# A change to a kernel

A Trainium2 kernel in Tile for eight cores. Each change is traced through the code before it is run; then its result is given, and at the end why.

## The inputs

From the reference program:

~~~python
D_MODEL = 1024
BATCH = 1
SEQ = 256
DEPTH = 2
D_MIX = D_MODEL
CONV_CH = D_MIX // 2
SGU_CH = D_MIX - CONV_CH
CONV_GROUPS = 8
SGU_HEADS = 4
SGU_HEAD_DIM = SGU_CH // SGU_HEADS
CONV_WIDTH = 31
CHUNK = 128
D_IN = 2 * CONV_CH + 2 * SGU_CH
D_FF = 2816
N_EXPERTS = 8
TOP_K = 2
N_DENSE = (DEPTH + 1) // 2
N_MOE = DEPTH // 2
EPS = 1e-6
kernel_name = "hybrid_conv_gmlp_moe_block"
_drawn_inputs = setup_float32
def setup_float32(seed: int = 0) -> dict:
    key = jax.random.key(0)
    ks = jax.random.split(key, 24)
    nrm = lambda k, shp, s: jax.random.normal(k, shp, jnp.float32) * s
    L = DEPTH
    return {
        "x": nrm(ks[0], (BATCH, SEQ, D_MODEL), 1.0),
        "norm_mix": 1.0 + nrm(ks[1], (L, D_MODEL), 0.05),
        "w_in": nrm(ks[2], (L, D_MODEL, D_IN), D_MODEL ** -0.5),
        "conv_w": nrm(ks[3], (L, CONV_WIDTH, 1, CONV_CH), CONV_WIDTH ** -0.5),
        "conv_b": nrm(ks[4], (L, CONV_CH), 0.02),
        "conv_ng": 1.0 + nrm(ks[5], (L, CONV_CH), 0.05),
        "conv_nb": nrm(ks[6], (L, CONV_CH), 0.02),
        "sgu_ng": 1.0 + nrm(ks[7], (L, SGU_CH), 0.05),
        "sgu_nb": nrm(ks[8], (L, SGU_CH), 0.02),
        "sgu_w": nrm(ks[9], (L, SGU_HEADS, CHUNK, CHUNK), CHUNK ** -0.5),
        "sgu_b": 1.0 + nrm(ks[10], (L, SGU_HEADS, CHUNK), 0.1),
        "w_out": nrm(ks[11], (L, D_MIX, D_MODEL), D_MIX ** -0.5),
        "norm_ffn": 1.0 + nrm(ks[12], (L, D_MODEL), 0.05),
        "ffn_wg": nrm(ks[13], (N_DENSE, D_MODEL, D_FF), D_MODEL ** -0.5),
        "ffn_wu": nrm(ks[14], (N_DENSE, D_MODEL, D_FF), D_MODEL ** -0.5),
        "ffn_wd": nrm(ks[15], (N_DENSE, D_FF, D_MODEL), D_FF ** -0.5),
        "moe_router": nrm(ks[16], (N_MOE, D_MODEL, N_EXPERTS), D_MODEL ** -0.5),
        "moe_wg": nrm(ks[17], (N_MOE, N_EXPERTS, D_MODEL, D_FF), D_MODEL ** -0.5),
        "moe_wu": nrm(ks[18], (N_MOE, N_EXPERTS, D_MODEL, D_FF), D_MODEL ** -0.5),
        "moe_wd": nrm(ks[19], (N_MOE, N_EXPERTS, D_FF, D_MODEL), D_FF ** -0.5),
        "norm_final": 1.0 + nrm(ks[20], (D_MODEL,), 0.05),
    }
def setup_float32(seed=0):
    import zlib
    import numpy as np
    out = dict(_drawn_inputs(seed))
    spreads = {}
    factors = {'conv_nb': 3.632, 'sgu_nb': 3.929}
    for name, (base, spread) in spreads.items():
        noise = np.random.default_rng([zlib.crc32(name.encode()), seed]).standard_normal(out[name].shape)
        drawn = base * np.exp(spread * noise) if base else spread * noise
        out[name] = __import__('jax').numpy.asarray(drawn.astype(out[name].dtype))
    for name, factor in factors.items():
        out[name] = (out[name] * factor).astype(out[name].dtype)
    return out
def setup_inputs():
    return {k: jnp.asarray(v).astype(jnp.bfloat16) for k, v in setup_float32(0).items()}
~~~

## The kernel

This version passes the check below. Parts that the changes do not touch are left out, as marked.

~~~python
import numpy as np
import concourse.bass as bass
from concourse import mybir
from concourse.masks import make_identity, make_upper_triangular
BF = mybir.dt.bfloat16
F32 = mybir.dt.float32
I32 = mybir.dt.int32
U32 = mybir.dt.uint32
AF = mybir.ActivationFunctionType
OP = mybir.AluOpType
G = [list(range(8))]
EPS = 1e-6
def input_shard_spec():
    c = ("core_a", "core_b", "hbm")
    p = ("core_a", "core_b")
    return {
        "conv_w": (None, None, None, c),
        "conv_b": (None, c),
        "conv_ng": (None, c),
        "conv_nb": (None, c),
        "sgu_ng": (None, c),
        "sgu_nb": (None, c),
# ... lines 23 to 31 left out
def kernel(tc, ins, outs):
    nc = tc.nc
    E = mybir.EngineType
    with tc.manual_schedule(engines={E.PE, E.Activation, E.DVE, E.SP}):
        _body(tc, ins, outs)
def _body(tc, ins, outs):
    nc = tc.nc
    sy, ac, ve, pe, gp = nc.sync, nc.scalar, nc.vector, nc.tensor, nc.gpsimd
    with tc.sbuf_pool(name="const", bufs=1) as cp, tc.sbuf_pool(name="wk", bufs=1) as wk, \
            tc.sbuf_pool(name="wt", bufs=1) as wt, tc.psum_pool(name="ps", bufs=4) as pp, tc.psum_pool(name="pg", bufs=1) as gpool:
        def ps(dt=F32):
            n = 512 if dt == F32 else 1024
            return pp.tile([128, n], dt, name="b")
        gbk = [gpool.tile([128, 512], F32, name=f"g{j}") for j in range(4)]
        gps = [gbk[j // 2][:, (j % 2) * 256:(j % 2) * 256 + 256] for j in range(8)]
        xin = wk.tile([128, 2, 1024], BF, name="xin", tag="A")
        for c in range(2):
            sy.dma_start(out=xin[:, c, :], in_=ins["x"][0][c * 128:(c + 1) * 128, :])
        pid = sy.partition_id()
        win, wou = [], []
        def gate(d, after):
            tc.add_manual_dep(d.ins, after.ins.name, mybir.DependencyInfo(mybir.DependencyClass.Sync, mybir.DependencyReason.DATA), reason="pace")
        def load_win(l, after=None):
            src = ins["w_in"][l].rearrange("(k p) e -> p k e", p=128)
            w = wt.tile([128, 8, 320], BF, name=f"win{l}", tag="win")
            win.append(w)
            oth = (pid // 2) * 2 + (1 - pid % 2)
            for lo, col in ((128, pid * 64 + 512), (0, pid * 64), (64, pid * 64 + 1024), (192, pid * 64 + 1536), (256, oth * 64 + 1536)):
                d = sy.dma_start(out=w[:, :, lo:lo + 64], in_=src[:, :, bass.ds(col, 64)])
                if after is not None:
                    gate(d, after)
                    after = None
        def load_wou(l, after=None):
            wo = wt.tile([128, 1024], BF, name=f"wou{l}", tag="wou")
            wou.append(wo)
            d = sy.dma_start(out=wo[0:64, :], in_=ins["w_out"][l][bass.ds(pid * 64, 64), :])
            if after is not None:
                gate(d, after)
            sy.dma_start(out=wo[64:128, :], in_=ins["w_out"][l][bass.ds(pid * 64 + 512, 64), :])
        load_win(0)
        pv = wk.tile([64, 128], BF, name="pv", tag="nsq")
        ve.memset(pv[:], 0.0)
        pw = wk.tile([64, 128], BF, name="pw", tag="nh0")
        ve.memset(pw[:], 0.0)
        dmy = cp.tile([128, 8], F32, name="dmy")
        ve.memset(dmy[:], 1.0)
        epst = cp.tile([128, 1], F32, name="epst")
        ve.memset(epst[:], EPS)
        cwv = ins["conv_w"][:].rearrange("l j o c -> l j (o c)")
        pn = wk.tile([16, 128], BF, name="pn", tag="mcs")
        ac.dma_start(out=pn[:], in_=ins["norm_mix"][:].rearrange("l (k p) -> (l k) p", p=128))
        ac.dma_start(out=pv[32:63, 0:64], in_=cwv[0])
        ac.dma_start(out=pv[32:47, 64:128], in_=cwv[0, 16:31])
        ac.dma_start(out=pv[16:18, 0:64], in_=ins["conv_b"][:])
        sgw = wk.tile([128, 2, 128], BF, name="sgw")
        sgb = wk.tile([1, 2, 128], BF, name="sgb")
        snb = wk.tile([128, 2, 64], BF, name="snb")
        xow = [wk.tile([32, 512], BF, name=f"xow{x}", tag=f"pay{x}") for x in range(2)]
        rtr = wk.tile([8, 128, 8], BF, name="rtr", tag="ag1A")
        sy.dma_start(out=sgw[:], in_=ins["sgu_w"][:, 0].rearrange("l t s -> t l s"))
        sy.dma_start(out=sgb[:], in_=ins["sgu_b"][:, 0].rearrange("(o l) t -> o l t", o=1))
        sy.dma_start(out=snb[:], in_=ins["sgu_nb"][:].rearrange("(o l) d -> o l d", o=1).broadcast_to([128, 2, 64]))
        sy.dma_start(out=pw[24:26, 0:64], in_=ins["conv_ng"][:])
        sy.dma_start(out=pw[26:28, 0:64], in_=ins["conv_nb"][:])
        sy.dma_start(out=pw[24:26, 64:128], in_=ins["sgu_ng"][:])
        sy.dma_start(out=pw[32:63, 0:64], in_=cwv[1])
        sy.dma_start(out=pw[32:47, 64:128], in_=cwv[1, 16:31])
        sy.dma_start(out=pw[0:16, :], in_=ins["norm_ffn"][:].rearrange("l (k p) -> (l k) p", p=128))
        sy.dma_start(out=pw[16:24, :], in_=ins["norm_final"][:].rearrange("(k p) -> k p", p=128))
        load_wou(0)
        for x in range(2):
            sy.dma_start(out=xow[x][:], in_=ins["x"][0][bass.ds(pid * 32, 32), x * 512:(x + 1) * 512])
        sy.dma_start(out=rtr[:], in_=ins["moe_router"][0].rearrange("(k p) e -> k p e", p=128))
        wg0 = wt.tile([128, 8, 352], BF, name="wg0", tag="wg0")
        wu0 = wt.tile([128, 8, 352], BF, name="wu0", tag="wu0")
        wd0 = wt.tile([128, 3, 1024], BF, name="wd0", tag="wd0")
        sy.dma_start(out=wg0[:], in_=ins["ffn_wg"][0].rearrange("(k p) f -> p k f", p=128))
        sy.dma_start(out=wu0[:], in_=ins["ffn_wu"][0].rearrange("(k p) f -> p k f", p=128))
        sy.dma_start(out=wd0[:, 0:2, :], in_=ins["ffn_wd"][0][0:256].rearrange("(k p) f -> p k f", p=128))
        sy.dma_start(out=wd0[0:96, 2, :], in_=ins["ffn_wd"][0][256:352])
        mwg, mwu, mwd = [], [], [[], []]
        for e in range(2):
            mwg.append(wt.tile([128, 8, 1408], BF, name=f"mwg{e}"))
            mwu.append(wt.tile([128, 8, 1408], BF, name=f"mwu{e}"))
        for q in range(4):
            mwd[0].append(wt.tile([128, 3, 1024], BF, name=f"mwd0_{q}"))
        idn = cp.tile([128, 128], BF, name="idn")
        make_identity(nc, idn[:])
        one = cp.tile([128, 128], BF, name="one")
        gp.memset(one[:], 1.0)
        idf = cp.tile([128, 128], F32, name="idf")
        make_identity(nc, idf[:])
        onef = cp.tile([128, 128], F32, name="onef")
        gp.memset(onef[:], 1.0)
        cpad = wk.tile([128, 286], BF, name="cpad")
        gp.memset(cpad[:], 0.0)
        cen = cp.tile([128, 64], F32, name="cen")
# ... lines 129 to 132 left out
        o64 = cp.tile([64, 64], BF, name="o64")
        gp.memset(o64[:], 1.0 / 64)
        om = cp.tile([128, 128], BF, name="om")
        gp.memset(om[:], 1.0 / 1024)
        upi = cp.tile([128, 128], BF, name="upi")
        make_upper_triangular(nc, upi[:], 1.0, diag=True)
        ups = cp.tile([128, 128], BF, name="ups")
        make_upper_triangular(nc, ups[:], 1.0, diag=False)
        iot = cp.tile([128, 256], BF, name="iot")
        gp.iota(iot[:], pattern=[[1, 256]], base=0, channel_multiplier=0, allow_small_or_imprecise_dtypes=True)
        io8 = cp.tile([32, 8], F32, name="io8")
        gp.iota(io8[:], pattern=[[1, 8]], base=0, channel_multiplier=0, allow_small_or_imprecise_dtypes=True)
        cnti = cp.tile([1, 4], I32, name="cnti")
        def table(f):
            ac.activation(dmy[:, 0:1], dmy[:, 1:2], f)
        def warm(n, bank=0):
            for _ in range(n):
                pe.matmul(gps[bank].rearrange("p (a b) -> p a b", a=2), lhsT=idn[:],
                          rhs=idn[:].unsqueeze(1).broadcast_to([128, 2, 128]), start=True, stop=True)
# ... lines 152 to 162 left out
        def feed(t, after=None):
            first = True
            while moe_q and t >= moe_q[0][0]:
                cost, dst, src = moe_q.pop(0)
                t -= cost
                if isinstance(dst, tuple):
                    e, q, c = dst
                    if e == 1 and q // 3 >= len(mwd[1]):
                        mwd[1].append(wt.tile([128, 3, 1024], BF, name=f"mwd1_{q // 3}", tag=("wg0", "wu0", "wd0", "mwd1_3")[q // 3]))
                    dst = mwd[e][q // 3][:, q % 3, c[0]:c[1]]
                d = sy.dma_start(out=dst, in_=src)
                if after is not None and first:
                    gate(d, after)
                first = False
        def evac(i, out, in_):
            if i % 2 == 0:
                return ve.tensor_copy(out, in_)
            return ac.copy(out, in_)
        def a2a(send, name):
            tg = {"a": "recv0", "c": "recv1", "e": "recv0", "z": "recv1"}[name]
            recv = [wk.tile([128, 8, 128], BF, name=f"recv{name}{x}", tag=f"{tg}{x}") for x in "AB"]
            with tc.collective(replica_groups=G, shared_outs=[r[:] for r in recv], sems=2, stream=name) as cc:
                inc = [cc.remote_dma_broadcast_einops(recv[x][:], send[x][:], remote_sem=cc.sems[x], rearrange="R p S f -> S p R f") for x in range(2)]
                for x in range(2):
                    cc.wait_inc(cc.sems[x], inc[x], acquire=[recv[x][:]])
            return recv
        def allgather(mine, name, kmajor=False):
            tg = {"b": "ag0", "d": "ag1"}[name]
            al = [wk.tile([128, 8, 128], BF, name=f"ag{name}{x}", tag=f"{tg}{x}") for x in "AB"]
# ... lines 192 to 202 left out
        def residual(xold):
            p = [ps(), ps()]
            for x in range(2):
                pe.matmul(p[x][:, 0:128], lhsT=idf[:], rhs=xold[:, x * 128:(x + 1) * 128], start=True, stop=False)
            return p
        def sum_norm(recv, p, g, name, want):
            sq = wk.tile([128, 256], BF, name="sq" + name, tag="nsq")
            xg = wk.tile([128, 8, 32], F32, name="xg" + name, tag="nxg")
# ... lines 211 to 219 left out
            rs = wk.tile([128, 32], F32, name="rs" + name, tag="nrs")
            ac.activation(rs[:], pm[:, 0:32], AF.Abs_reciprocal_sqrt, bias=epst[:])
            h = [wk.tile([128, 128], want, name=f"h{name}{x}", tag=f"nh{x}") for x in range(2)]
# ... lines 223 to 225 left out
            def save():
                xn = wk.tile([128, 256], F32, name="x" + name, tag="xn" + str(int(name) % 2))
                for x in range(2):
                    ve.tensor_copy(xn[:, x * 128:(x + 1) * 128], p[x][:, 0:128])
                return xn
            return save, h
        last = [None]
        def send_tile(name):
            send = [wk.tile([128, 8, 128], BF, name=f"send{name}{x}", tag=f"send{x}") for x in range(2)]
            return send, [t[:].rearrange("p s (k t) -> p k s t", t=32) for t in send]
        def bank(j, i):
            return gps[2 * j + i]
        def evac_bank(j, sv):
            last[0] = evac(j, sv[j // 2][:, 2 * (j % 2):2 * (j % 2) + 2], gbk[j][:].rearrange("p (i s t) -> p i s t", i=2, t=32))
        def mixer(l, hT, hC, R=None, r0=None):
# ... lines 241 to 243 left out
            def mm_g(k):
                pe.matmul(pg[0:64, 0:256], lhsT=w[:, k, 128:192], rhs=hT(k), start=(k == 0), stop=(k == 7))
            def mm_au(k):
                pe.matmul(pau[:, 0:256], lhsT=w[:, k, 0:128], rhs=hT(k), start=(k == 0), stop=(k == 7))
            def mm_v(k, n):
                pe.matmul(pvs[n][:, 0:128], lhsT=hC(k, n), rhs=w[:, k, 192:320], start=(k == 0), stop=(k == 7))
            th = wk.tile([64, 256], F32, name=f"th{l}", tag="mA")
            vg = wk.tile([128, 2, 128], F32, name=f"vg{l}", tag="mB")
            if R is not None:
# ... lines 253 to 258 left out
                pgR = wk.tile([64, 256], F32, name="pgR", tag="mD")
# ... lines 260 to 263 left out
                consts1(0)
# ... lines 265 to 282 left out
            ug = wk.tile([128, 256], F32, name=f"ug{l}", tag="mC")
            if R is not None:
                th2 = wk.tile([64, 256], F32, name="th2", tag="mD")
# ... lines 286 to 290 left out
            else:
# ... lines 292 to 298 left out
            if R is not None:
                post_conv()
            st = wk.tile([128, 2, 6], F32, name=f"st{l}", tag="mst")
            mv = wk.tile([128, 2, 2], F32, name=f"mv{l}", tag="mmv")
            rv = wk.tile([128, 2], F32, name=f"rv{l}", tag="mrv")
            vh = wk.tile([128, 2, 64], BF, name=f"vh{l}", tag="mvh")
# ... lines 305 to 309 left out
            for n in range(2):
                ve.tensor_scalar(out=vh[:, n, :], in0=vg[:, n, 0:64], scalar1=mv[:, n, 0:1], scalar2=rv[:, n:n + 1], op0=OP.subtract, op1=OP.mult)
            psp = ps()
            yT = wk.tile([128, 256], BF, name=f"yT{l}", tag="myT")
            sq = wk.tile([64, 256], BF, name=f"csq{l}", tag="mcs")
            ac.activation(sq[:], pc[0:64, 0:256], AF.Square, bias=bc[l][:])
# ... lines 316 to 320 left out
            rc = wk.tile([64, 256], F32, name=f"rc{l}", tag="mA")
            ac.activation(rc[:], pvv[0:64, 0:256], AF.Abs_reciprocal_sqrt, bias=epst[0:64, :])
            t2 = wk.tile([128, 2, 128], F32, name=f"t2{l}", tag="mB")
# ... lines 324 to 327 left out
            tt = wk.tile([64, 256], F32, name=f"tt{l}", tag="mD")
# ... lines 329 to 337 left out
        table(AF.Abs_reciprocal_sqrt)
        warm(4)
        ssq = wk.tile([128, 2], F32, name="ssq")
        junk = wk.tile([128, 2, 1024], BF, name="junk", tag="B")
        for c in range(2):
            ac.activation(junk[:, c, :], xin[:, c, :], AF.Square, accum_out=ssq[:, c:c + 1])
        r0 = wk.tile([128, 2], F32, name="r0")
        ac.activation(r0[:], ssq[:], AF.Abs_reciprocal_sqrt, bias=epst[:], scale=1.0 / 1024)
        table(AF.Gelu)
        par = cp.tile([128, 64], F32, name="par")
        par2 = cp.tile([128, 64], F32, name="par2")
        gffn = [par2[:, 0:8], par2[:, 8:16]]
        gfin = par2[:, 16:24]
        hT0 = wk.tile([128, 8, 256], BF, name="hT0", tag="C")
        parn = cp.tile([128, 16], F32, name="parn")
        gmix = [parn[:, 0:8], parn[:, 8:16]]
# ... lines 354 to 356 left out
        for c in range(2):
            p = ps(BF)
            for k in range(8):
                pe.transpose(p[:, k * 128:(k + 1) * 128], xin[:, c, k * 128:(k + 1) * 128], idn[:])
            if c == 0:
                ppv = gps[2].bitcast(BF)
                pe.transpose(ppv[:, 0:64], pv[:], idn[0:64, 0:64])
            ve.tensor_tensor(out=hT0[:, :, c * 128:(c + 1) * 128], in0=p[:].rearrange("p (k t) -> p k t", k=8),
                             in1=gmix[0].unsqueeze(2).broadcast_to([128, 8, 128]), op=OP.mult)
        ve.tensor_copy(par[:], ppv[:, 0:64])
        dg = wk.tile([128, 2, 128], F32, name="dg", tag="nxg")
        for n in range(2):
            ve.tensor_scalar(out=dg[:, n, :], in0=idn[:], scalar1=r0[:, n:n + 1], scalar2=None, op0=OP.mult)
        warm(4)
        cw = [cp.tile([128, 16, 64], BF, name=f"cw{l}") for l in range(2)]
        bc = [cp.tile([64, 1], F32, name=f"bc{l}") for l in range(2)]
        wsT = [cp.tile([128, 128], BF, name=f"wsT{l}") for l in range(2)]
        Bt = [cp.tile([128, 128], F32, name=f"Bt{l}") for l in range(2)]
        def build_cw(l):
            eng = gp
            eng.tensor_tensor(out=cw[l][:], in0=cen[:].unsqueeze(1).broadcast_to([128, 16, 64]),
                              in1=(par, par2)[l][:, 32:48].unsqueeze(2).broadcast_to([128, 16, 64]), op=OP.mult)
        def consts0(l):
            cb = cp.tile([64, 1], BF, name=f"cbb{l}")
            ve.tensor_copy(cb[:], par[0:64, 16 + l:17 + l])
            pb = gps[7]
            pe.matmul(pb[0:64, 0:1], lhsT=o64[:], rhs=cb[:], start=True, stop=True)
            ve.tensor_tensor(out=bc[l][:], in0=par[0:64, 16 + l:17 + l], in1=pb[0:64, 0:1], op=OP.subtract)
        def consts1(l):
            pt = gps[2].bitcast(BF)
            pe.transpose(pt[:, 0:128], sgw[:, l, :], idn[:])
            ve.tensor_tensor(out=wsT[l][:], in0=pt[:, 0:128], in1=upi[:], op=OP.mult)
        def consts2(l):
            pB = gps[3]
            pe.matmul(pB[64:128, 0:128], lhsT=snb[:, l, :], rhs=wsT[l][:], start=True, stop=False)
            pe.matmul(pB[64:128, 0:128], lhsT=one[0:1, 0:64], rhs=sgb[0:1, l, :], start=False, stop=True)
            ve.tensor_copy(Bt[l][64:128, :], pB[64:128, 0:128])
        consts0(0)
        build_cw(0)
        Rb = wk.tile([128, 256], F32, name="Rb", tag="xn1")
        def bcast_r():
            pR = gps[4]
            for n in range(2):
                pe.matmul(pR[:, n * 128:(n + 1) * 128], lhsT=onef[:], rhs=dg[:, n, :], start=True, stop=True)
            return pR
        def post_conv():
            consts2(0)
            ppw = gps[6].bitcast(BF)
            pe.transpose(ppw[:, 0:64], pw[:], idn[0:64, 0:64])
            ve.tensor_copy(par2[:], ppw[:, 0:64])
# ... lines 407 to 412 left out
        xT = wk.tile([128, 256], F32, name="xT0", tag="xn0")
        ve.tensor_copy(xT[:], pxo[:, 0:256])
        rtf = cp.tile([128, 8, 8], F32, name="rtf")
# ... lines 416 to 430 left out
        consts1(1)
        consts2(1)
        warm(12)
        act = wk.tile([128, 3, 256], BF, name="act0")
        kk = [128, 128, 96]
        def gu(f, pq, k0, k1):
            m = kk[f]
            for u, wsrc in enumerate((wg0, wu0)):
                for k in range(k0, k1):
                    pe.matmul(pq[u][0:m, 0:256], lhsT=wsrc[:, k, f * 128:f * 128 + m], rhs=a1[k // 4][:, k % 4], start=(k == 0), stop=(k == 7))
        def glu(f, pq):
            m = kk[f]
            sg = wk.tile([128, 256], F32, name=f"sg{f}", tag=f"sgm{f}")
            ac.activation(sg[0:m, :], pq[0][0:m, 0:256], AF.Silu)
            ve.tensor_tensor(out=act[0:m, f, :], in0=sg[0:m, :], in1=pq[1][0:m, 0:256], op=OP.mult)
# ... lines 446 to 454 left out
        send, sv = send_tile("f")
        def down(j, i, q):
            k = 2 * j + i
            pe.matmul(bank(j, i), lhsT=wd0[0:kk[q], q, k * 128:(k + 1) * 128], rhs=act[0:kk[q], q, :], start=(q == 0), stop=(q == 2))
# ... lines 459 to 487 left out
        h3b = wk.tile([128, 256], BF, name="h3b")
# ... lines 489 to 493 left out
        pth = ps(BF)
        for k in range(8):
            pe.transpose(pth[0:32, k * 128:(k + 1) * 128], h3b[:, k * 32:(k + 1) * 32], idn[:])
        pay = [wk.tile([32, 512], BF, name=f"pay{x}", tag=f"pay{x}") for x in range(2)]
        lg = wk.tile([32, 8], F32, name="lg")
        ve.tensor_copy(lg[:], pl[0:32, 0:8])
        m8 = wk.tile([32, 8], F32, name="m8")
        ve.max(m8[:], lg[:])
        dl = wk.tile([32, 4], F32, name="dl")
        ve.tensor_tensor(out=dl[:, 0:1], in0=m8[:, 1:2], in1=m8[:, 0:1], op=OP.subtract)
        ac.activation(dl[:, 1:2], dl[:, 0:1], AF.Tanh, scale=0.5)
        ac.copy(pay[0][:], pth[0:32, 0:512])
        ac.copy(pay[1][:], pth[0:32, 512:1024])
        i8 = wk.tile([32, 8], U32, name="i8")
        ve.max_index(i8[:], m8[:], lg[:])
        ve.tensor_copy(dl[:, 2:4], i8[:, 0:2])
        oh = wk.tile([32, 4, 8], F32, name="oh")
        for q in range(2):
            ve.tensor_scalar(out=oh[:, q, :], in0=io8[:], scalar1=dl[:, 2 + q:3 + q], scalar2=0.5, op0=OP.is_equal, op1=OP.mult)
        ve.tensor_tensor(out=oh[:, 2, :], in0=oh[:, 0, :], in1=oh[:, 1, :], op=OP.add)
        ve.tensor_tensor(out=oh[:, 3, :], in0=oh[:, 1, :], in1=oh[:, 0, :], op=OP.subtract)
        gd = wk.tile([32, 8], BF, name="gd")
        ig = ve.scalar_tensor_tensor(out=gd[:], in0=oh[:, 3, :], scalar=dl[:, 1:2], in1=oh[:, 2, :], op0=OP.mult, op1=OP.add)
        x3 = sv3()
        hall = [wk.tile([128, 2, 512], BF, name=f"hall{x}", tag=f"ag1{x}") for x in "AB"]
        gall = wk.tile([128, 2, 8], BF, name="gall")
# ... lines 520 to 527 left out
        warm(20)
        vpid = ve.partition_id()
        gt = wk.tile([128, 2, 2], F32, name="gt")
        ve.tensor_copy(gt[:], gall[:, :, bass.ds((vpid // 2) * 2, 2)])
        mb = wk.tile([128, 2, 2], BF, name="mb")
        ve.tensor_scalar(out=mb[:], in0=gt[:], scalar1=0.0, scalar2=None, op0=OP.is_gt)
        mf = wk.tile([128, 2, 2], F32, name="mf")
        ve.tensor_scalar(out=mf[:], in0=gt[:], scalar1=0.0, scalar2=None, op0=OP.is_gt)
        pk = ps()
# ... lines 537 to 542 left out
        po = wk.tile([128, 6], F32, name="po")
        ve.tensor_copy(po[:], pk[:, 0:6])
        cnt = wk.tile([1, 4], I32, name="cnt")
        ve.tensor_scalar(out=cnt[0:1, 0:2], in0=po[0:1, 4:6], scalar1=64.0, scalar2=None, op0=OP.max)
        P = wk.tile([128, 2, 2, 256], BF, name="P", tag="send0")
        PG = wk.tile([128, 2, 2, 256], BF, name="PG", tag="send1")
        for e in range(2):
            for c in range(2):
                ve.tensor_scalar(out=P[:, c, e, :], in0=iot[:], scalar1=po[:, 2 * c + e:2 * c + e + 1], scalar2=mf[:, c, e:e + 1], op0=OP.is_equal, op1=OP.mult)
        n2 = wk.tile([1, 2], F32, name="n2")
        ve.tensor_scalar(out=n2[:], in0=po[0:1, 4:6], scalar1=128.5, scalar2=255.0, op0=OP.is_gt, op1=OP.mult)
        ve.tensor_scalar(out=cnt[0:1, 2:4], in0=n2[:], scalar1=1.0, scalar2=None, op0=OP.add)
        nE = {}
        def load_n(e):
            for eng in (pe, ac, ve):
                rg = eng.value_load(cnt[0:1, e:e + 1], min_val=64, max_val=256)
                eng.move_shape([eng.shape_register(e)], [[(1, rg)]])
                nE[(eng, e)] = eng.shape_register(e)
        def load_b2():
            for e in range(2):
                rg = pe.value_load(cnt[0:1, 2 + e:3 + e], min_val=1, max_val=256)
                pe.move_shape([pe.shape_register(4 + e)], [[(1, rg)]])
                nE[("b2", e)] = pe.shape_register(4 + e)
        load_n(0)
        hse = [wk.tile([128, 8, 256], BF, name="hs0", tag="A"), wk.tile([128, 8, 256], BF, name="hs1", tag="B")]
        sgt = []
        for i in range(3):
            t = wk.tile([128, 256], F32, name=f"sgm{i}", tag=f"sgm{i}")
            gp.memset(t[:], 0.0)
            sgt.append(t)
        ys = [[wk.tile([128, 1024], BF, name=f"ys{e}{x}", tag=("ag0", "recv0")[e] + x) for x in "AB"] for e in range(2)]
        def dyn_copy(i, e, out, in_):
            if i % 2 == 0:
                ve.tensor_copy(out.shape_from_register(nE[(ve, e)]), in_.shape_from_register(nE[(ve, e)]))
            else:
                ac.activation(out.shape_from_register(nE[(ac, e)]), in_.shape_from_register(nE[(ac, e)]), AF.Copy)
        def gather(e):
            r = nE[(pe, e)]
            for j in range(4):
                p = ps()
                for i in range(2):
                    k = 2 * j + i
                    for c in range(2):
                        pe.matmul(p[:, i * 256:(i + 1) * 256].shape_from_register(r), lhsT=hall[k // 4][:, c, (k % 4) * 128:(k % 4) * 128 + 128],
                                  rhs=P[:, c, e, :].shape_from_register(r), start=(c == 0), stop=(c == 1))
                for i in range(2):
                    dyn_copy(i, e, hse[e][:, 2 * j + i, :], p[:, i * 256:(i + 1) * 256])
        aTs = [wk.tile([128, 11, 256], BF, name=f"aT{e}", tag="C" if e == 0 else "Cx") for e in range(1)]
        def gate_up(e, f, aT):
            r = nE[(pe, e)]
            p = [gps[2 * (f % 4)], gps[2 * (f % 4) + 1]]
            for u, wsrc in enumerate((mwg[e], mwu[e])):
                for k in range(8):
                    pe.matmul(p[u].shape_from_register(r), lhsT=wsrc[:, k, f * 128:(f + 1) * 128],
                              rhs=hse[e][:, k, :].shape_from_register(r), start=(k == 0), stop=(k == 7))
            sg = sgt[f % 3]
            ac.activation(sg[:].shape_from_register(nE[(ac, e)]), p[0].shape_from_register(nE[(ac, e)]), AF.Silu)
            ve.tensor_tensor(out=aT[:, f, :], in0=sg[:], in1=p[1], op=OP.mult)
        Gm = wk.tile([128, 2, 2, 256], BF, name="Gm")
        def build_pg():
            for e in range(2):
                for c in range(2):
                    ve.tensor_scalar(out=PG[:, c, e, :], in0=P[:, c, e, :], scalar1=gt[:, c, e:e + 1], scalar2=None, op0=OP.mult)
        def build_g():
            for e in range(2):
                p = ps(BF)
                for b in range(2):
                    for c in range(2):
                        pe.transpose(p[:, b * 256 + c * 128:b * 256 + c * 128 + 128], PG[:, c, e, b * 128:(b + 1) * 128], idn[:])
                for b in range(2):
                    evac(b, Gm[:, e, b, :].rearrange("p (q c) -> p c q", c=2), p[:, b * 256:(b + 1) * 256].rearrange("p (c q) -> p c q", c=2))
        def down_e(e, aT):
            r = nE[(pe, e)]
            yd = wk.tile([128, 8, 256], BF, name=f"yd{e}", tag="A" if e == 0 else "B")
            for j in range(4):
                for i in range(2):
                    k = 2 * j + i
                    for f in range(11):
                        pe.matmul(bank(j, i).shape_from_register(r), lhsT=mwd[e][f // 3][:, f % 3, k * 128:(k + 1) * 128],
                                  rhs=aT[:, f, :].shape_from_register(r), start=(f == 0), stop=(f == 10))
                evac(j, yd[:, 2 * j:2 * j + 2, :], gbk[j][:].rearrange("p (i t) -> p i t", i=2))
            return yd
        def slotmajor(e, b, yd):
            p = ps(BF)
            for k in range(8):
                pe.transpose(p[:, k * 128:(k + 1) * 128], yd[:, k, b * 128:(b + 1) * 128], idn[:])
            ve.tensor_copy(ys[e][b][:, 0:512], p[:, 0:512])
            ac.copy(ys[e][b][:, 512:1024], p[:, 512:1024])
        def comb(e, b, j, i, first, last):
            k = 2 * j + i
            o, q = bank(j, i), Gm[:, e, b, :]
            if b == 1:
                o = o.shape_from_register(nE[("b2", e)])
                q = q.shape_from_register(nE[("b2", e)])
            pe.matmul(o, lhsT=ys[e][b][:, k * 128:(k + 1) * 128], rhs=q, start=first, stop=last)
        gather(0)
        aT = aTs[0]
# ... lines 640 to 647 left out
        yd0 = down_e(0, aT)
        aT = wk.tile([128, 11, 256], BF, name="aT1", tag="C")
        for f in range(11):
            gate_up(1, f, aT)
            if f == 1:
                slotmajor(0, 0, yd0)
            if f == 3:
                slotmajor(0, 1, yd0)
        yd1 = down_e(1, aT)
        load_b2()
        send, sv = send_tile("z")
        for j in range(4):
            comb(0, 0, j, 0, True, False)
            comb(0, 1, j, 0, False, False)
        slotmajor(1, 0, yd1)
        slotmajor(1, 1, yd1)
        for j in range(4):
            comb(1, 0, j, 0, False, False)
            comb(1, 1, j, 0, False, True)
            comb(0, 0, j, 1, True, False)
            comb(0, 1, j, 1, False, False)
            comb(1, 0, j, 1, False, False)
            comb(1, 1, j, 1, False, True)
            evac_bank(j, sv)
# ... lines 672 to 676 left out
        fin = [wk.tile([32, 512], BF, name=f"fin{x}", tag=f"pay{x}") for x in range(2)]
        fall = [wk.tile([128, 2, 512], BF, name=f"fall{x}", tag=f"ag0{x}") for x in "AB"]
# ... lines 679 to 690 left out
~~~

## The check

Each version is built for the chip and then run in the instruction-level simulator with its race detector on. The run must end, and the outputs must be finite and agree with the reference within bounds. A version can fail by a data race, a semaphore race, a deadlock, NaN or inf, wrong values, a read of memory that it has not written, or a refusal by the build. The simulator fills memory that was never written with NaN and refuses most reads of bytes that still belong to an earlier tile. Tile gives a tile its slot at its first write; tiles of one tag take their slots in the order in which the code first writes them, while other ready work may be reordered; a deadlock over slots is found when the kernel is built. The race detector takes semaphore waits and drains, with what follows from them, as order. Queue order serves between TensorE's matmuls and transposes, except in the row-tile case below; on another engine it does not order a compute instruction's write after an earlier compute instruction's read, whatever the distance. It also counts as data races, when nothing orders them, two engines on one PSUM bank and 32-partition quadrant, reads included; two matmuls from different row tiles of one tiling mode into one bank and quadrant; and two Pool instructions in which different Q7 cores both read or both write the same 16 partitions, the cores being counted from each operand's start partition. A wait on an engine's compute instruction covers its earlier compute instructions. Most reads of SBUF or PSUM bytes last written under another tensor's name are refused, padding included.

## Change 1, to the kernel above

~~~diff
--- before.py
+++ after.py
@@ -48,6 +48,8 @@
         for c in range(2):
             sy.dma_start(out=xin[:, c, :], in_=ins["x"][0][c * 128:(c + 1) * 128, :])
         pid = sy.partition_id()
+        vpid = ve.partition_id()
+        voff = (vpid % 2) * 64
         win, wou = [], []
         def gate(d, after):
             tc.add_manual_dep(d.ins, after.ins.name, mybir.DependencyInfo(mybir.DependencyClass.Sync, mybir.DependencyReason.DATA), reason="pace")
@@ -55,9 +57,8 @@
             src = ins["w_in"][l].rearrange("(k p) e -> p k e", p=128)
             w = wt.tile([128, 8, 320], BF, name=f"win{l}", tag="win")
             win.append(w)
-            oth = (pid // 2) * 2 + (1 - pid % 2)
-            for lo, col in ((128, pid * 64 + 512), (0, pid * 64), (64, pid * 64 + 1024), (192, pid * 64 + 1536), (256, oth * 64 + 1536)):
-                d = sy.dma_start(out=w[:, :, lo:lo + 64], in_=src[:, :, bass.ds(col, 64)])
+            for lo, col, m in ((128, pid * 64 + 512, 64), (0, pid * 64, 64), (64, pid * 64 + 1024, 64), (192, (pid // 2) * 128 + 1536, 128)):
+                d = sy.dma_start(out=w[:, :, lo:lo + m], in_=src[:, :, bass.ds(col, m)])
                 if after is not None:
                     gate(d, after)
                     after = None
@@ -80,6 +81,7 @@
         cwv = ins["conv_w"][:].rearrange("l j o c -> l j (o c)")
         pn = wk.tile([16, 128], BF, name="pn", tag="mcs")
         ac.dma_start(out=pn[:], in_=ins["norm_mix"][:].rearrange("l (k p) -> (l k) p", p=128))
+        ac.activation(dmy[:, 0:1], dmy[:, 1:2], AF.Abs_reciprocal_sqrt)
         ac.dma_start(out=pv[32:63, 0:64], in_=cwv[0])
         ac.dma_start(out=pv[32:47, 64:128], in_=cwv[0, 16:31])
         ac.dma_start(out=pv[16:18, 0:64], in_=ins["conv_b"][:])
@@ -88,25 +90,27 @@
         snb = wk.tile([128, 2, 64], BF, name="snb")
         xow = [wk.tile([32, 512], BF, name=f"xow{x}", tag=f"pay{x}") for x in range(2)]
         rtr = wk.tile([8, 128, 8], BF, name="rtr", tag="ag1A")
+        wg0 = wt.tile([128, 8, 352], BF, name="wg0", tag="wg0")
+        wu0 = wt.tile([128, 8, 352], BF, name="wu0", tag="wu0")
+        wd0 = wt.tile([128, 3, 1024], BF, name="wd0", tag="wd0")
         sy.dma_start(out=sgw[:], in_=ins["sgu_w"][:, 0].rearrange("l t s -> t l s"))
         sy.dma_start(out=sgb[:], in_=ins["sgu_b"][:, 0].rearrange("(o l) t -> o l t", o=1))
         sy.dma_start(out=snb[:], in_=ins["sgu_nb"][:].rearrange("(o l) d -> o l d", o=1).broadcast_to([128, 2, 64]))
+        load_wou(0)
+        sy.dma_start(out=wg0[:, 0:4], in_=ins["ffn_wg"][0][0:512].rearrange("(k p) f -> p k f", p=128))
         sy.dma_start(out=pw[24:26, 0:64], in_=ins["conv_ng"][:])
         sy.dma_start(out=pw[26:28, 0:64], in_=ins["conv_nb"][:])
+        sy.dma_start(out=wg0[:, 4:8], in_=ins["ffn_wg"][0][512:1024].rearrange("(k p) f -> p k f", p=128))
         sy.dma_start(out=pw[24:26, 64:128], in_=ins["sgu_ng"][:])
         sy.dma_start(out=pw[32:63, 0:64], in_=cwv[1])
+        sy.dma_start(out=wu0[:, 0:4], in_=ins["ffn_wu"][0][0:512].rearrange("(k p) f -> p k f", p=128))
         sy.dma_start(out=pw[32:47, 64:128], in_=cwv[1, 16:31])
         sy.dma_start(out=pw[0:16, :], in_=ins["norm_ffn"][:].rearrange("l (k p) -> (l k) p", p=128))
         sy.dma_start(out=pw[16:24, :], in_=ins["norm_final"][:].rearrange("(k p) -> k p", p=128))
-        load_wou(0)
+        sy.dma_start(out=wu0[:, 4:8], in_=ins["ffn_wu"][0][512:1024].rearrange("(k p) f -> p k f", p=128))
         for x in range(2):
             sy.dma_start(out=xow[x][:], in_=ins["x"][0][bass.ds(pid * 32, 32), x * 512:(x + 1) * 512])
         sy.dma_start(out=rtr[:], in_=ins["moe_router"][0].rearrange("(k p) e -> k p e", p=128))
-        wg0 = wt.tile([128, 8, 352], BF, name="wg0", tag="wg0")
-        wu0 = wt.tile([128, 8, 352], BF, name="wu0", tag="wu0")
-        wd0 = wt.tile([128, 3, 1024], BF, name="wd0", tag="wd0")
-        sy.dma_start(out=wg0[:], in_=ins["ffn_wg"][0].rearrange("(k p) f -> p k f", p=128))
-        sy.dma_start(out=wu0[:], in_=ins["ffn_wu"][0].rearrange("(k p) f -> p k f", p=128))
         sy.dma_start(out=wd0[:, 0:2, :], in_=ins["ffn_wd"][0][0:256].rearrange("(k p) f -> p k f", p=128))
         sy.dma_start(out=wd0[0:96, 2, :], in_=ins["ffn_wd"][0][256:352])
         mwg, mwu, mwd = [], [], [[], []]
@@ -261,7 +265,7 @@
                 ac.activation(th[:], pgR[:], AF.Tanh, scale=0.5)
                 for k in range(8):
                     mm_au(k)
-                consts1(0)
+                wst0 = consts1(0)
                 for n in range(2):
                     for k in range(8):
                         mm_v(k, n)
@@ -288,6 +292,7 @@
                 ve.tensor_tensor(out=cpad[64:128, 14:270], in0=th2[:], in1=pau[0:64, 0:256], op=OP.mult)
                 ve.tensor_tensor(out=ug[64:128, :], in0=pau[64:128, 0:256], in1=Rb[64:128, :], op=OP.mult)
                 ac.activation(ug[64:128, :], ug[64:128, :], AF.Gelu)
+                wst0()
             else:
                 ve.scalar_tensor_tensor(out=cpad[0:64, 30:286], in0=th[:], scalar=1.0, in1=pau[0:64, 0:256], op0=OP.add, op1=OP.mult)
                 ve.scalar_tensor_tensor(out=cpad[64:128, 14:270], in0=th[:], scalar=1.0, in1=pau[0:64, 0:256], op0=OP.add, op1=OP.mult)
@@ -296,8 +301,6 @@
             pc = ps()
             for j in range(16):
                 pe.matmul(pc[0:64, 0:256], lhsT=cw[l][:, j, :], rhs=cpad[:, j:j + 256], start=(j == 0), stop=(j == 15))
-            if R is not None:
-                post_conv()
             st = wk.tile([128, 2, 6], F32, name=f"st{l}", tag="mst")
             mv = wk.tile([128, 2, 2], F32, name=f"mv{l}", tag="mmv")
             rv = wk.tile([128, 2], F32, name=f"rv{l}", tag="mrv")
@@ -307,12 +310,16 @@
             for n in range(2):
                 ve.bn_aggr(mv[:, n, :], st[:, n, :])
             ac.activation(rv[:], mv[:, :, 1], AF.Abs_reciprocal_sqrt, bias=epst[:])
+            if R is not None:
+                consts0(0)
+            sq = wk.tile([64, 256], BF, name=f"csq{l}", tag="mcs")
+            ac.activation(sq[:], pc[0:64, 0:256], AF.Square, bias=bc[l][:])
             for n in range(2):
-                ve.tensor_scalar(out=vh[:, n, :], in0=vg[:, n, 0:64], scalar1=mv[:, n, 0:1], scalar2=rv[:, n:n + 1], op0=OP.subtract, op1=OP.mult)
+                ve.tensor_scalar(out=vh[:, n, :], in0=vg[:, n, bass.ds(voff, 64)], scalar1=mv[:, n, 0:1], scalar2=rv[:, n:n + 1], op0=OP.subtract, op1=OP.mult)
+            if R is not None:
+                post_conv()
             psp = ps()
             yT = wk.tile([128, 256], BF, name=f"yT{l}", tag="myT")
-            sq = wk.tile([64, 256], BF, name=f"csq{l}", tag="mcs")
-            ac.activation(sq[:], pc[0:64, 0:256], AF.Square, bias=bc[l][:])
             pvv = ps()
             pe.matmul(pvv[0:64, 0:256], lhsT=o64[:], rhs=sq[:], start=True, stop=True)
             for n in range(2):
@@ -335,7 +342,6 @@
                 evac_bank(j, sv)
             table(AF.Abs_reciprocal_sqrt)
             return send
-        table(AF.Abs_reciprocal_sqrt)
         warm(4)
         ssq = wk.tile([128, 2], F32, name="ssq")
         junk = wk.tile([128, 2, 1024], BF, name="junk", tag="B")
@@ -355,18 +361,19 @@
         pe.transpose(ppn[:, 0:16], pn[:], idn[0:16, 0:16])
         ve.tensor_copy(parn[:], ppn[:, 0:16])
         for c in range(2):
-            p = ps(BF)
-            for k in range(8):
-                pe.transpose(p[:, k * 128:(k + 1) * 128], xin[:, c, k * 128:(k + 1) * 128], idn[:])
-            if c == 0:
-                ppv = gps[2].bitcast(BF)
-                pe.transpose(ppv[:, 0:64], pv[:], idn[0:64, 0:64])
-            ve.tensor_tensor(out=hT0[:, :, c * 128:(c + 1) * 128], in0=p[:].rearrange("p (k t) -> p k t", k=8),
-                             in1=gmix[0].unsqueeze(2).broadcast_to([128, 8, 128]), op=OP.mult)
-        ve.tensor_copy(par[:], ppv[:, 0:64])
+            for x in range(2):
+                p = ps(BF)
+                for k in range(4):
+                    pe.transpose(p[:, k * 128:(k + 1) * 128], xin[:, c, (4 * x + k) * 128:(4 * x + k + 1) * 128], idn[:])
+                if c == 0 and x == 1:
+                    ppv = gps[2].bitcast(BF)
+                    pe.transpose(ppv[:, 0:64], pv[:], idn[0:64, 0:64])
+                ve.tensor_tensor(out=hT0[:, 4 * x:4 * x + 4, c * 128:(c + 1) * 128], in0=p[:, 0:512].rearrange("p (k t) -> p k t", k=4),
+                                 in1=gmix[0][:, 4 * x:4 * x + 4].unsqueeze(2).broadcast_to([128, 4, 128]), op=OP.mult)
         dg = wk.tile([128, 2, 128], F32, name="dg", tag="nxg")
         for n in range(2):
             ve.tensor_scalar(out=dg[:, n, :], in0=idn[:], scalar1=r0[:, n:n + 1], scalar2=None, op0=OP.mult)
+        ve.tensor_copy(par[:], ppv[:, 0:64])
         warm(4)
         cw = [cp.tile([128, 16, 64], BF, name=f"cw{l}") for l in range(2)]
         bc = [cp.tile([64, 1], F32, name=f"bc{l}") for l in range(2)]
@@ -376,22 +383,23 @@
             eng = gp
             eng.tensor_tensor(out=cw[l][:], in0=cen[:].unsqueeze(1).broadcast_to([128, 16, 64]),
                               in1=(par, par2)[l][:, 32:48].unsqueeze(2).broadcast_to([128, 16, 64]), op=OP.mult)
+        cbs = [cp.tile([64, 1], BF, name=f"cbb{l}") for l in range(2)]
+        for l in range(2):
+            ve.tensor_copy(cbs[l][:], par[0:64, 16 + l:17 + l])
         def consts0(l):
-            cb = cp.tile([64, 1], BF, name=f"cbb{l}")
-            ve.tensor_copy(cb[:], par[0:64, 16 + l:17 + l])
+            cb = cbs[l]
             pb = gps[7]
             pe.matmul(pb[0:64, 0:1], lhsT=o64[:], rhs=cb[:], start=True, stop=True)
             ve.tensor_tensor(out=bc[l][:], in0=par[0:64, 16 + l:17 + l], in1=pb[0:64, 0:1], op=OP.subtract)
         def consts1(l):
             pt = gps[2].bitcast(BF)
             pe.transpose(pt[:, 0:128], sgw[:, l, :], idn[:])
-            ve.tensor_tensor(out=wsT[l][:], in0=pt[:, 0:128], in1=upi[:], op=OP.mult)
+            return lambda: ve.tensor_tensor(out=wsT[l][:], in0=pt[:, 0:128], in1=upi[:], op=OP.mult)
         def consts2(l):
             pB = gps[3]
             pe.matmul(pB[64:128, 0:128], lhsT=snb[:, l, :], rhs=wsT[l][:], start=True, stop=False)
             pe.matmul(pB[64:128, 0:128], lhsT=one[0:1, 0:64], rhs=sgb[0:1, l, :], start=False, stop=True)
             ve.tensor_copy(Bt[l][64:128, :], pB[64:128, 0:128])
-        consts0(0)
         build_cw(0)
         Rb = wk.tile([128, 256], F32, name="Rb", tag="xn1")
         def bcast_r():
@@ -428,7 +436,7 @@
         load_wou(1, last[0])
         feed(9.5)
         consts0(1)
-        consts1(1)
+        consts1(1)()
         consts2(1)
         warm(12)
         act = wk.tile([128, 3, 256], BF, name="act0")
@@ -501,19 +509,19 @@
         ve.max(m8[:], lg[:])
         dl = wk.tile([32, 4], F32, name="dl")
         ve.tensor_tensor(out=dl[:, 0:1], in0=m8[:, 1:2], in1=m8[:, 0:1], op=OP.subtract)
+        ac.copy(pay[0][:], pth[0:32, 0:512])
         ac.activation(dl[:, 1:2], dl[:, 0:1], AF.Tanh, scale=0.5)
-        ac.copy(pay[0][:], pth[0:32, 0:512])
         ac.copy(pay[1][:], pth[0:32, 512:1024])
         i8 = wk.tile([32, 8], U32, name="i8")
         ve.max_index(i8[:], m8[:], lg[:])
-        ve.tensor_copy(dl[:, 2:4], i8[:, 0:2])
-        oh = wk.tile([32, 4, 8], F32, name="oh")
+        oh = wk.tile([32, 2, 8], F32, name="oh")
+        ve.tensor_tensor(out=oh[:], in0=io8[:].unsqueeze(1).broadcast_to([32, 2, 8]), in1=i8[:, 0:2].unsqueeze(2).broadcast_to([32, 2, 8]), op=OP.is_equal)
         for q in range(2):
-            ve.tensor_scalar(out=oh[:, q, :], in0=io8[:], scalar1=dl[:, 2 + q:3 + q], scalar2=0.5, op0=OP.is_equal, op1=OP.mult)
-        ve.tensor_tensor(out=oh[:, 2, :], in0=oh[:, 0, :], in1=oh[:, 1, :], op=OP.add)
-        ve.tensor_tensor(out=oh[:, 3, :], in0=oh[:, 1, :], in1=oh[:, 0, :], op=OP.subtract)
+            ve.tensor_scalar(out=dl[:, 2 + q:3 + q], in0=dl[:, 1:2], scalar1=(-0.5, 0.5)[q], scalar2=0.5, op0=OP.mult, op1=OP.add)
+        gd0 = wk.tile([32, 8], F32, name="gd0")
+        ve.tensor_scalar(out=gd0[:], in0=oh[:, 0, :], scalar1=dl[:, 2:3], scalar2=None, op0=OP.mult)
         gd = wk.tile([32, 8], BF, name="gd")
-        ig = ve.scalar_tensor_tensor(out=gd[:], in0=oh[:, 3, :], scalar=dl[:, 1:2], in1=oh[:, 2, :], op0=OP.mult, op1=OP.add)
+        ig = ve.scalar_tensor_tensor(out=gd[:], in0=oh[:, 1, :], scalar=dl[:, 3:4], in1=gd0[:], op0=OP.mult, op1=OP.add)
         x3 = sv3()
         hall = [wk.tile([128, 2, 512], BF, name=f"hall{x}", tag=f"ag1{x}") for x in "AB"]
         gall = wk.tile([128, 2, 8], BF, name="gall")
@@ -525,14 +533,14 @@
             for x, t in enumerate((hall[0], gall, hall[1])):
                 cc.wait_inc(cc.sems[x], inc[x], acquire=[t[:]])
         feed(100, ig)
-        warm(20)
-        vpid = ve.partition_id()
+        warm(10)
+        gsl = gall[:, :, bass.ds((vpid // 2) * 2, 2)]
+        mb = wk.tile([128, 2, 2], BF, name="mb")
+        ve.tensor_scalar(out=mb[:], in0=gsl, scalar1=0.0, scalar2=None, op0=OP.is_gt)
+        mf = wk.tile([128, 2, 2], F32, name="mf")
+        ve.tensor_scalar(out=mf[:], in0=gsl, scalar1=0.0, scalar2=None, op0=OP.is_gt)
         gt = wk.tile([128, 2, 2], F32, name="gt")
-        ve.tensor_copy(gt[:], gall[:, :, bass.ds((vpid // 2) * 2, 2)])
-        mb = wk.tile([128, 2, 2], BF, name="mb")
-        ve.tensor_scalar(out=mb[:], in0=gt[:], scalar1=0.0, scalar2=None, op0=OP.is_gt)
-        mf = wk.tile([128, 2, 2], F32, name="mf")
-        ve.tensor_scalar(out=mf[:], in0=gt[:], scalar1=0.0, scalar2=None, op0=OP.is_gt)
+        ve.tensor_copy(gt[:], gsl)
         pk = ps()
         pe.matmul(pk[:, 4:6], lhsT=one[:], rhs=mb[:, 0, :], start=True, stop=False)
         pe.matmul(pk[:, 4:6], lhsT=one[:], rhs=mb[:, 1, :], start=False, stop=True)
@@ -540,18 +548,12 @@
         pe.matmul(pk[:, 2:4], lhsT=ups[:], rhs=mb[:, 1, :], start=True, stop=False)
         pe.matmul(pk[:, 2:4], lhsT=one[:], rhs=mb[:, 0, :], start=False, stop=True)
         warm(5)
+        cnt = wk.tile([1, 4], I32, name="cnt")
+        ve.tensor_scalar(out=cnt[0:1, 0:2], in0=pk[0:1, 4:6], scalar1=64.0, scalar2=None, op0=OP.max)
         po = wk.tile([128, 6], F32, name="po")
         ve.tensor_copy(po[:], pk[:, 0:6])
-        cnt = wk.tile([1, 4], I32, name="cnt")
-        ve.tensor_scalar(out=cnt[0:1, 0:2], in0=po[0:1, 4:6], scalar1=64.0, scalar2=None, op0=OP.max)
         P = wk.tile([128, 2, 2, 256], BF, name="P", tag="send0")
         PG = wk.tile([128, 2, 2, 256], BF, name="PG", tag="send1")
-        for e in range(2):
-            for c in range(2):
-                ve.tensor_scalar(out=P[:, c, e, :], in0=iot[:], scalar1=po[:, 2 * c + e:2 * c + e + 1], scalar2=mf[:, c, e:e + 1], op0=OP.is_equal, op1=OP.mult)
-        n2 = wk.tile([1, 2], F32, name="n2")
-        ve.tensor_scalar(out=n2[:], in0=po[0:1, 4:6], scalar1=128.5, scalar2=255.0, op0=OP.is_gt, op1=OP.mult)
-        ve.tensor_scalar(out=cnt[0:1, 2:4], in0=n2[:], scalar1=1.0, scalar2=None, op0=OP.add)
         nE = {}
         def load_n(e):
             for eng in (pe, ac, ve):
@@ -560,9 +562,14 @@
                 nE[(eng, e)] = eng.shape_register(e)
         def load_b2():
             for e in range(2):
-                rg = pe.value_load(cnt[0:1, 2 + e:3 + e], min_val=1, max_val=256)
-                pe.move_shape([pe.shape_register(4 + e)], [[(1, rg)]])
-                nE[("b2", e)] = pe.shape_register(4 + e)
+                for eng in (pe, ac):
+                    rg = eng.value_load(cnt[0:1, 2 + e:3 + e], min_val=1, max_val=256)
+                    eng.move_shape([eng.shape_register(4 + e)], [[(1, rg)]])
+                    nE[(eng, "b2", e)] = eng.shape_register(4 + e)
+        def build_p(e):
+            for c in range(2):
+                ve.tensor_scalar(out=P[:, c, e, :], in0=iot[:], scalar1=po[:, 2 * c + e:2 * c + e + 1], scalar2=mf[:, c, e:e + 1], op0=OP.is_equal, op1=OP.mult)
+        build_p(0)
         load_n(0)
         hse = [wk.tile([128, 8, 256], BF, name="hs0", tag="A"), wk.tile([128, 8, 256], BF, name="hs1", tag="B")]
         sgt = []
@@ -611,31 +618,41 @@
                         pe.transpose(p[:, b * 256 + c * 128:b * 256 + c * 128 + 128], PG[:, c, e, b * 128:(b + 1) * 128], idn[:])
                 for b in range(2):
                     evac(b, Gm[:, e, b, :].rearrange("p (q c) -> p c q", c=2), p[:, b * 256:(b + 1) * 256].rearrange("p (c q) -> p c q", c=2))
-        def down_e(e, aT):
+        def down_j(e, aT, yd, j):
             r = nE[(pe, e)]
-            yd = wk.tile([128, 8, 256], BF, name=f"yd{e}", tag="A" if e == 0 else "B")
-            for j in range(4):
+            for i in range(2):
+                k = 2 * j + i
+                for f in range(11):
+                    pe.matmul(bank(j, i).shape_from_register(r), lhsT=mwd[e][f // 3][:, f % 3, k * 128:(k + 1) * 128],
+                              rhs=aT[:, f, :].shape_from_register(r), start=(f == 0), stop=(f == 10))
+            evac(j, yd[:, 2 * j:2 * j + 2, :], gbk[j][:].rearrange("p (i t) -> p i t", i=2))
+        def slotmajor(e, j, yd):
+            for b in range(2):
+                p = ps(BF)
                 for i in range(2):
-                    k = 2 * j + i
-                    for f in range(11):
-                        pe.matmul(bank(j, i).shape_from_register(r), lhsT=mwd[e][f // 3][:, f % 3, k * 128:(k + 1) * 128],
-                                  rhs=aT[:, f, :].shape_from_register(r), start=(f == 0), stop=(f == 10))
-                evac(j, yd[:, 2 * j:2 * j + 2, :], gbk[j][:].rearrange("p (i t) -> p i t", i=2))
-            return yd
-        def slotmajor(e, b, yd):
-            p = ps(BF)
-            for k in range(8):
-                pe.transpose(p[:, k * 128:(k + 1) * 128], yd[:, k, b * 128:(b + 1) * 128], idn[:])
-            ve.tensor_copy(ys[e][b][:, 0:512], p[:, 0:512])
-            ac.copy(ys[e][b][:, 512:1024], p[:, 512:1024])
-        def comb(e, b, j, i, first, last):
-            k = 2 * j + i
-            o, q = bank(j, i), Gm[:, e, b, :]
+                    pe.transpose(p[:, i * 128:(i + 1) * 128], yd[:, 2 * j + i, b * 128:(b + 1) * 128], idn[:])
+                o, q = ys[e][b][:, j * 256:(j + 1) * 256], p[:, 0:256]
+                if b == 0:
+                    ve.tensor_copy(o, q)
+                else:
+                    r = nE[(ac, "b2", e)]
+                    ac.activation(o.shape_from_register(r), q.shape_from_register(r), AF.Copy)
+        def comb(e, b, o, k, first, last):
+            q = Gm[:, e, b, :]
             if b == 1:
-                o = o.shape_from_register(nE[("b2", e)])
-                q = q.shape_from_register(nE[("b2", e)])
+                o = o.shape_from_register(nE[(pe, "b2", e)])
+                q = q.shape_from_register(nE[(pe, "b2", e)])
             pe.matmul(o, lhsT=ys[e][b][:, k * 128:(k + 1) * 128], rhs=q, start=first, stop=last)
+        def comb_k(o, k):
+            comb(0, 0, o, k, True, False)
+            comb(0, 1, o, k, False, False)
+            comb(1, 0, o, k, False, False)
+            comb(1, 1, o, k, False, True)
         gather(0)
+        build_p(1)
+        n2 = wk.tile([1, 2], F32, name="n2")
+        ve.tensor_scalar(out=n2[:], in0=po[0:1, 4:6], scalar1=128.5, scalar2=255.0, op0=OP.is_gt, op1=OP.mult)
+        ve.tensor_scalar(out=cnt[0:1, 2:4], in0=n2[:], scalar1=1.0, scalar2=None, op0=OP.add)
         aT = aTs[0]
         for f in range(11):
             gate_up(0, f, aT)
@@ -645,30 +662,36 @@
                 build_g()
         load_n(1)
         gather(1)
-        yd0 = down_e(0, aT)
+        yd0 = wk.tile([128, 8, 256], BF, name="yd0", tag="A")
+        for j in range(4):
+            down_j(0, aT, yd0, j)
+        load_b2()
         aT = wk.tile([128, 11, 256], BF, name="aT1", tag="C")
         for f in range(11):
             gate_up(1, f, aT)
-            if f == 1:
-                slotmajor(0, 0, yd0)
-            if f == 3:
-                slotmajor(0, 1, yd0)
-        yd1 = down_e(1, aT)
-        load_b2()
+            if 1 <= f <= 4:
+                slotmajor(0, f - 1, yd0)
         send, sv = send_tile("z")
-        for j in range(4):
-            comb(0, 0, j, 0, True, False)
-            comb(0, 1, j, 0, False, False)
+        yd1 = wk.tile([128, 8, 256], BF, name="yd1", tag="B")
+        def comb_j(j):
+            for i in range(2):
+                comb_k(bank(j, i), 2 * j + i)
+            if j < 3:
+                evac_bank(j, sv)
+        down_j(1, aT, yd1, 0)
+        down_j(1, aT, yd1, 1)
         slotmajor(1, 0, yd1)
+        down_j(1, aT, yd1, 2)
         slotmajor(1, 1, yd1)
-        for j in range(4):
-            comb(1, 0, j, 0, False, False)
-            comb(1, 1, j, 0, False, True)
-            comb(0, 0, j, 1, True, False)
-            comb(0, 1, j, 1, False, False)
-            comb(1, 0, j, 1, False, False)
-            comb(1, 1, j, 1, False, True)
-            evac_bank(j, sv)
+        comb_j(0)
+        down_j(1, aT, yd1, 3)
+        slotmajor(1, 2, yd1)
+        comb_j(1)
+        comb_j(2)
+        slotmajor(1, 3, yd1)
+        for i in range(2):
+            comb_k(gbk[3 * (1 - i)][:, 0:256], 6 + i)
+            evac(i, sv[1][:, 2 + i], gbk[3 * (1 - i)][:, 0:256].rearrange("p (s t) -> p s t", t=32))
         table(AF.Abs_reciprocal_sqrt)
         recv = a2a(send, "z")
         pr = residual(x3)
~~~

### Trace

1. Inventory, in diff order.
- `vpid` and `voff = (vpid % 2) * 64` on the vector engine, at the top.
- `load_win`: the two 64-column loads at 192 and 256 become one 128-column load from `(pid // 2) * 128 + 1536`.
- Table warm moves to just after the `pn` DMA. `wg0`, `wu0` loads are split by k halves; `load_wou(0)` goes earlier.
- Mixer: `wst0`, `post_conv`, `consts0(0)` and `sq` move; `vh` reads `vg[:, n, bass.ds(voff, 64)]`.
- `hT0`: four half-bank transposes; `par` copy later; `cbs` tiles made once.
- Router: `oh` [32,2,8], `gd0`, `dl[:, 2:4]` gates. `gsl` is read in place of `gt`. `cnt[0:1, 0:2]` is computed from `pk` in PSUM.
- `build_p(e)` split; `n2`, `cnt[2:4]` after `gather(0)`; `load_b2` also on ScalarE, shape registers 4 and 5.
- `down_j`, `slotmajor(e, j, yd)`, `comb`, `comb_k`; the tail is interleaved; tags A, B, C, send0/1, ag0, recv0; banks `gbk[0..3]`.

2. `win` columns. The pair load puts the even core's 64 columns at 192..255 and the odd core's at 256..319. The old code put the core's own columns first. Core 3: `voff` = 64, the load starts at 1*128+1536 = 1664, and its own columns start at 3*64+1536 = 1728, which is local offset 64. Core 2: offset 0. The statistics cover both halves, so order does not matter to them if they read all 128 (those lines are left out). The `bass.ds(voff, 64)` read closes the selection.

3. Early moves. `dmy` is set by `ve.memset(dmy[:], 1.0)` before the table warm. `wg0[:, 0:4]` takes rows 0..511 and `[:, 4:8]` rows 512..1023, so all eight k slices are written; `wu0` likewise. `wd0` is unchanged.

4. Is `wsT[0]` written before `consts2(0)`? `consts1(0)` leaves the transpose in `gps[2]` (left half of `gbk[1]`) and `wst0()` runs in the first `R is not None` branch, after Gelu. `post_conv()` comes after `vh`, so later. Whether a left-out mixer line touches `gbk[1]` between them cannot be seen. Layer 1 calls `consts1(1)()` at once, so `consts2(1)` has its operand.

5. Is `bc[0]` written before `sq`? `consts0(0)` stands just before `ac.activation(sq[:], ..., bias=bc[l][:])`. Its input `cbs[0]` is copied from `par`, whose copy from `ppv` precedes it in the code. Between the `ppv` transpose and that copy, the printed PE work is transposes into `ps` banks, which leaves `gps[2]` intact. Closed by `ve.tensor_copy(par[:], ppv[:, 0:64])` standing ahead of the `cbs` loop.

6. `hT0`: for x = 0 columns k 0..3, for x = 1 k 4..7, each 512 BF16 in a fresh bank; `gmix[0][:, 4x:4x+4]` matches. All eight k for both chunks get written.

7. Gates. Old: 0.5(oh0+oh1) + t·0.5(oh1−oh0). New: `dl[2]` = 0.5−0.5t for the first choice and `dl[3]` = 0.5+0.5t for the second. The values agree. `i8[:, 0:2]` is U32 in a comparison with F32 `io8`; VectorE computes in fp32 and indices below 8 are exact. `oh` has one SBUF start quadrant for both inputs.

8. `cnt[0:1, 0:2]` reads `pk[0:1, 4:6]`, one PSUM input, legal. `po` is copied afterward, before `build_p(0)`. `gather(0)` reads only `P[:, c, 0, :]`; `build_p(1)` precedes `gather(1)`. `cnt[0:1, 2:4]` is written after `gather(0)` and `load_b2` follows `down_j(0, ..., 3)`. The values are 1 when the count is at most 128, and 256 otherwise.

9. `slotmajor`. For b = 0: `ve.tensor_copy(o, q)` writes all 256 columns of `ys[e][0]` per j; four j give 1024. For b = 1: `ac.activation(o.shape_from_register(r), q.shape_from_register(r), AF.Copy)` with `r = nE[(ac, "b2", e)]`. The register holds a free-dimension size, set by `move_shape(..., [[(1, rg)]])`. In `o` the partitions are slots and the free columns are features. With r = 1, only column j*256 is written: columns 0, 256, 512, 768, four of 1024.

10. How does `comb` read them? `pe.matmul(o, lhsT=ys[e][b][:, k * 128:(k + 1) * 128], rhs=q, ...)`. The register cuts `o` and `q` to one token column, but `lhsT` is not shaped: all 128 feature columns are loaded. For k = 0 columns 0..127 are read and only column 0 is written; for k = 1 columns 128..255, none written; for k = 7 columns 896..1023, none.

11. Does another line fill `ys[e][1]`? The tile line `ys = [[wk.tile([128, 1024], BF, ...` is followed by no memset, unlike `sgt`, which has `gp.memset(t[:], 0.0)`. The removed `slotmajor` wrote both halves of `ys` fully, with `ve.tensor_copy(ys[e][b][:, 0:512], ...)` and `ac.copy(ys[e][b][:, 512:1024], ...)`, for b = 1 too. Nothing printed in the new version replaces that.

12. Is the register 1 in this run? There are 256 tokens with two choices over 8 experts: 512 assignments, 64 on average. A count above 128 can hold for at most three experts. So on most cores at least one of the two is at most 128, giving r = 1. The path is met whatever the schedule.

13. What lies in the unwritten bytes? `ys[0][1]` takes tag `ag0B`, whose earlier holder is `agbB`; `ys[1][1]` takes `recv0B`, earlier holding receive tiles. Those bytes belong to another tensor, so the read is refused. Arithmetic would be harmless, since the `Gm` rows for slots 128..255 are zero, but the check looks at the read itself.

14. Remaining tail. `send` z shares tags with `P` and `PG`; its first write, `evac_bank(0, sv)`, follows their last readers, `gather(1)` and `build_g`. `yd1` (tag B) is first written after the last `gate_up(1, ...)` read of `hs1`. The last pair uses `gbk[3]` for k = 6, after its `down_j` evacuation, and `gbk[0]` for k = 7, after `evac_bank(0)`. The slices `sv[1][:, 2 + i]` are the right ones for k = 6, 7. No deadlock appears there.

15. Weighing. Weight layout, gates and bank reuse hold on the printed lines. The certain fault is the partially written `ys[e][1]`, first met by `comb(0, 1, ...)` or `comb(1, 1, ...)` on a core whose expert has at most 128 tokens. The forecast is a refused read of bytes still holding an earlier tile's data.

Verdict before the run: it reads memory that it has not written, or goes out of bounds (chance of passing: 4 in 100).

### Result

The version read memory that it had not written, or went out of bounds.

~~~text
concourse.bass_interp.WorkerFailure: Worker process crashed during simulation: 1 (exit code 1), 2 (exit code 1), 3 (exit code 1), 4 (exit code 1), 5 (exit code 1), 6 (exit code 1), 7 (exit code 1), 8 (exit code 1)
Worker 1 raised RuntimeError: Attempt to read data for sbuf tensor ys0B_1145 (id: 160) accessed memory that's potentially conflicting with
- agbB_514 (line 195, id: 90)
(The other workers' errors are in this exception's `raised`, and on stderr.)
~~~

## Trying a fix

Steps 9 to 13 found this fault: `ys0B_1145` in the message is `ys[0][1]`, and `agbB_514` is the earlier holder of tag `ag0B`. A repair must write all 1024 columns; a memset does so for both experts and keeps the register-sized copies.

~~~diff
--- before.py
+++ after.py
@@ -579,4 +579,6 @@
             sgt.append(t)
         ys = [[wk.tile([128, 1024], BF, name=f"ys{e}{x}", tag=("ag0", "recv0")[e] + x) for x in "AB"] for e in range(2)]
+        for e in range(2):
+            gp.memset(ys[e][1][:], 0.0)
         def dyn_copy(i, e, out, in_):
             if i % 2 == 0:
~~~

Every byte of `ys[0][1]` and `ys[1][1]` now belongs to the new tile before a short copy, and the unwritten columns hold zeros, which meet zero rows of `Gm`. The pattern is that of `sgt`. The memsets move the first write of tags `ag0B` and `recv0B` earlier, but after their old readers in the code, so no slot deadlock is expected. The larger risk is a second fault in the reordered tail that the crash hid. Chance of passing: 82 in 100.

The patched version passed the check.

The run confirms that the two memsets, taken together, clear the refusal and that no second fault showed; the patched version was not run on a chip. The patch cures the fault for the check and keeps the short ScalarE copies, at the price of two more Pool writes. The try's "must write all 1024 columns" is too strong: not running `comb(e, 1, ...)` at r = 1 would also avoid the read.

## Why change 1 failed

The deciding rule is the check's: most reads of bytes last written under another tensor's name are refused, a matmul's `lhsT` included, whatever they are multiplied by. Before the change the two full half copies in `slotmajor` wrote every column of both blocks and so protected `comb`, whose `lhsT` was uncut then too.

A chip likely suffers no harm (not run). At r = 1 no token has a slot from 128 up, so those `Gm` rows are zero, and the stale bytes are BF16 data of earlier `ag`/`recv` tiles, zero in the product if finite.

On a chip. Only the checker objects to this; by the code and the pages no harm to the result on a chip follows (not run).

The trace in hindsight. The trace's forecast was right. Steps 9 to 11 decided it, and the message confirms the first pair of tiles in step 13.

Step 4 is false in "`wst0()` runs in the first `R is not None` branch": that branch holds `wst0 = consts1(0)`, and `wst0()` is called in the second, the one with `th2`. The order it needed still holds.

Steps 2 and 4 left doubts on unprinted lines, the statistics and the use of `gbk[1]`; the patched version keeps those lines and passes, which settles them for the simulator only. Step 12's bound holds: 4 × 129 = 516 exceeds 512, so at most three experts pass 128.

To carry over. When a change shortens a tile's write by a count register, check that every later read of it, stationary `lhsT` operands included, stays within what was written, along the same dimension, or that the remainder is written under the tile's own name before that read.
